# A change to a kernel

A Trainium2 kernel in Tile. Each change is traced through the code before it is run; then its result is given, and at the end why.

## The inputs

From the reference program:

~~~python
D_MODEL = 1024
BATCH = 1
SEQ = 2048
DEPTH = 1
DEC_BATCH = 1
DEC_SEQ = 64
PAST_LEN = 256
CHUNK = 64
D_MIX = D_MODEL
D_B = D_MIX // 4
POOL_WINDOWS = (2, 4, 8, 16)
N_POOL = len(POOL_WINDOWS)
POOL_GROUP = D_B // N_POOL
POOL_BUF = max(POOL_WINDOWS) - 1
HEAD_DIM = 64
N_HEADS_C = 4
D_C = N_HEADS_C * HEAD_DIM
Q_BLOCK = 128
K_BLOCK = 128
D_A = D_MIX - D_B - D_C
LRU_BLOCK = 64
N_LRU_BLOCKS = D_A // LRU_BLOCK
CONV_W = 4
LRU_C = 8.0
D_IN = 2 * D_A + D_B + 3 * D_C
SPLITS = (D_A, 2 * D_A, 2 * D_A + D_B, 2 * D_A + D_B + D_C, 2 * D_A + D_B + 2 * D_C)
D_FF = 256 * (-(-(8 * D_MODEL) // (3 * 256)))
EPS = 1e-6
kernel_name = "hymba_rglru_pool_stickbreaking_stream_step"
_first_inputs = setup_inputs
_narrow_inputs = setup_inputs
~~~

The reference program's inputs, by name, type and shape:

~~~text
x_prompt: float32 [1, 2048, 1024]
x_sample: float32 [1, 64, 1024]
cache_k: float32 [1, 1, 256, 4, 64]
cache_v: float32 [1, 1, 256, 4, 64]
state_conv: float32 [1, 1, 3, 512]
state_lru: float32 [1, 1, 512]
state_pool: float32 [1, 1, 15, 256]
attn_norm: float32 [1, 1024]
w_in: float32 [1, 1024, 2048]
conv_w: float32 [1, 4, 512]
conv_b: float32 [1, 512]
gate_a_w: float32 [1, 8, 64, 64]
gate_a_b: float32 [1, 8, 64]
gate_x_w: float32 [1, 8, 64, 64]
gate_x_b: float32 [1, 8, 64]
lru_lambda: float32 [1, 512]
pool_w: float32 [1, 4, 64, 64]
pool_scale: float32 [1, 256]
q_norm: float32 [1, 64]
k_norm: float32 [1, 64]
w_out: float32 [1, 1024, 1024]
ffn_norm: float32 [1, 1024]
w_gate: float32 [1, 1024, 2816]
w_up: float32 [1, 1024, 2816]
w_down: float32 [1, 2816, 1024]
~~~

## The kernel

This version passes the check below. Parts that the changes do not touch are left out, as marked.

~~~python
import math
from contextlib import contextmanager
PRM = {'accf': 2.0, 'aend': 0.0, 'alag': 15.0, 'alag0': 20.0, 'aspan': 4.0, 'att': 100.0, 'b_C': 5.0, 'b_K': 2.0, 'b_V': 2.0, 'b_aTh': 2.0, 'b_aTl': 2.0, 'b_hl': 1.0, 'b_ms': 2.0, 'b_om': 2.0, 'b_raw': 3.0, 'b_rbk': 1.0, 'b_vT': 1.0, 'b_vf': 3.0, 'b_vp': 2.0, 'b_vs': 2.0, 'b_x2': 2.0, 'b_xh': 3.0, 'b_xk': 3.0, 'b_xr': 3.0, 'b_xt': 2.0, 'cpos': 0.0, 'db': 1.0, 'ev': 0.0, 'fine': 1.0, 'ge': 0.0, 'gelb': 2.0, 'h2p': 3.0, 'lru': 100.0, 'md': 2.0, 'mhp': 0.0, 'mlast': 6.0, 'nmm': 3.0, 'nt': 100.0, 'o0': 'P0_P1_p0_G0_m0_A0_L0_R0_p1_S_l0_m1_B0_n0_A1_L1_l1_G1_R1_n1_b0_B1_A2_G2_G3_A3_R2_b1_X_Q0_Q1_R3_q0_u0_K0_q1_K1_u1_k0_k1_V_w0_w1', 'o1': 'A0_G0_A1_R0_G1_S_A2_R1_B0_G2_A3_R2_G3_B1_X_Q0_b0_R3_Q1_K0_q0_q1_u0_V_u1_K1_k0_w0_b1_k1_w1', 'o3': 'A0_G0_A1_R0_B0_G1_A2_R1_b0_G2_R2_G3_B1_A3_b1_R3', 'qlo': 1.0, 'sqb': 1.0, 'stt': 0.0, 'stt0': 2.0, 'vl': 1.0, 'vpp': 0.0, 'wd0': 1.0, 'wd1': 2.0, 'wl': 300.0, 'wm': 0.0, 'wod': 6.0, 'wok': 4.0, 'wsp': 100.0, 'xpl': 6.0, 'xrp': 0.0}
def prm(n,d):
    return type(d)(PRM.get(n,d))
from contextlib import ExitStack
import concourse.bass as bass
import concourse.tile as tile
from concourse import mybir
from concourse._compat import with_exitstack
F32 = mybir.dt.float32
F32R = mybir.dt.float32r
BF16 = mybir.dt.bfloat16
AF = mybir.ActivationFunctionType
ALU = mybir.AluOpType
AX = mybir.AxisListType
PSUM = bass.MemoryType.PSUM
DRAM = bass.MemoryType.DRAM
P = 128
D = 1024
KD = D // P
SEQ = 2048
NS = 64
T = SEQ + NS
PAST = 256
NH = 4
HD = 64
FF = 2816
NF = FF // P
EPS = 1e-6
GW = 512
NG = SEQ // GW
HIST = 3
PB = 15
SHIFT = 10.0
PAR = {}
_o = 0
for _n, _w in (("cw", 16), ("cb", 4), ("gab", 4), ("gxb", 4), ("lam", 4), ("h0", 4), ("sconv", 12),
               ("spool", 30), ("psc", 2), ("gn1", 8), ("invw", 2), ("cinv", 32), ("qn", 1), ("kn", 1)):
    PAR[_n] = (_o, _w)
    _o += _w
NPAR = _o
@with_exitstack
def hybrid_layer(ctx: ExitStack, tc: tile.TileContext, x_all, x_t, w_in, w_out, w_gu, w_dn, par, gates, poolw,
                 gn2, ident_in, cache_k, cache_v, y, new_k, new_v, o_conv, o_lru, o_pool):
    nc = tc.nc
    act, dve, gp, pe, sp = nc.scalar, nc.vector, nc.gpsimd, nc.tensor, nc.sync
    @contextmanager
    def hp(n, d=0):
        o = prm(n, d)
        if o > 0:
            with tc.high_priority(o):
                yield
        elif o < 0:
            old = tc.cur_priority
            tc.cur_priority = old - o
            try:
                yield
            finally:
                tc.cur_priority = tc.cur_priority + o
        else:
            yield
    def wrap(n, f):
        def g(*a, **k):
            with hp(n):
                return f(*a, **k)
        return g
    def mm(out, lhsT, rhs, start, stop):
        pe.matmul(out, lhsT, rhs, start=start, stop=stop)
    def mm3(out, lh, ll, rh, rl, start, stop):
        mm(out, lh, rh, start, False)
        mm(out, lh, rl, False, False)
        mm(out, ll, rh, False, stop)
    def rest(out, hi, src):
        gp.tensor_tensor(out, src, hi, ALU.subtract)
    dram = ctx.enter_context(tc.tile_pool(name="dram", bufs=1, space=DRAM))
    kscr = [dram.tile([NH, P, GW], F32, name=f"kscr{g}") for g in range(NG)]
    vscr = [dram.tile([GW, NH, P], F32, name=f"vscr{g}") for g in range(NG)]
    qscr = [dram.tile([NH, HD, 2, GW], F32, name=f"qscr{g}") for g in range(NG)]
    qkrow = [[[dram.tile([2, GW], F32, name=f"row{g}{w}{j}") for j in range(2)] for w in range(2)] for g in range(NG)]
    qkrow_s = [[dram.tile([2, NS], F32, name=f"rows{w}{j}") for j in range(2)] for w in range(2)]
    mix = [dram.tile([KD, P, GW], F32, name=f"mix{g}") for g in range(NG)]
    kscr_s = dram.tile([NH, P, PAST + NS], F32, name="kscr_s")
    vscr_s = dram.tile([PAST + NS, NH, P], F32, name="vscr_s")
    vtscr = [dram.tile([NH // 2, P, GW], F32, name=f"vtscr{g}") for g in range(NG)]
    vtscr_s = dram.tile([NH // 2, P, NS], F32, name="vtscr_s")
    qscr_s = dram.tile([NH, HD, 2, NS], F32, name="qscr_s")
    mix_s = dram.tile([KD, P, NS], F32, name="mix_s")
    wkept = {}
    xrow = [dram.tile([1, GW + (NS if g == 0 else 0)], F32, name=f"xrow{g}") for g in range(NG)]
    CH = [(i * 256, 256 + (NS if i == 3 else 0)) for i in range(SEQ // 256)]
    x1all = dram.tile([KD, P, T], F32, name="x1all")
    x1row = dram.tile([1, T], F32, name="x1row")
    wsc = [[dram.tile([P, 4, 512], F32, name=f"wsc{p}_{j}") for j in range(2)] for p in range(NF // 2)]
    BL = ("b11", "t2", "b21", "t1", "t3", "b22", "t4")
    hsc = [None] + [{b: dram.tile([P, 4, T // 6], F32, name=f"hsc{g}{b}") for b in BL} for g in (1, 2)]
    cp = ctx.enter_context(tc.tile_pool(name="cp", bufs=1))
    ident = cp.tile([P, P], F32, name="ident")
    mhalf = cp.tile([P, 4], F32, name="mhalf")
    gp.memset(mhalf, -0.5)
    ones = cp.tile([P, 1], F32, name="ones")
    gp.memset(ones, 1.0)
    gn2_sb = cp.tile([P, KD], F32, name="gn2_sb")
    TOK = [(t * P, P) for t in range(SEQ // P)] + [(SEQ, NS)]
    ENG = {"act": mybir.EngineType.Activation, "dve": mybir.EngineType.DVE, "pool": mybir.EngineType.Pool}
    @contextmanager
    def behind(*engines):
        with ExitStack() as es:
            ins = nc.cur_bb.bb.instructions
            for e in engines:
                for i in reversed(ins):
                    if i.engine == ENG[e]:
                        es.enter_context(tc.issue_after(i))
                        break
            yield
    def inv_rms(sm, ss, n, w):
        rs = sm.tile([P, 10], F32, name="rs")
        dve.tensor_scalar(rs[:n, :w], ss, 1.0 / D, EPS, ALU.mult, ALU.add)
        rs2 = sm.tile([P, 10], F32, name="rs2")
        gp.tensor_tensor(rs2[:n, :w], rs[:n, :w], mhalf[:n, 0:1].to_broadcast([n, w]), ALU.pow)
        return rs2
    psA = ExitStack()
    psum = psA.enter_context(tc.tile_pool(name="psA", bufs=2, space=PSUM))
    def ps_mm():
        return psum.tile([P, 512], F32, name="mm", tag="mm", bufs=prm("nmm", 3))
    def ps_st(k):
        if k == 0:
            return ps_mm()
        if k == 1:
            return ps_t().rearrange('p a b -> p (a b)')
        if k == 2:
            return psum.tile([P, GW], F32, name="z", tag="z", bufs=prm("nz", 2))
        return psum.tile([P, GW], F32, name="av", tag="av", bufs=1)
    def ps_g():
        return psum.tile([P, 512], F32, name="gm", tag="gm", bufs=1) if prm("gt", 0) else ps_mm()
    def ps_t():
        return psum.tile([P, 4, P], F32, name="tp", tag="tp", bufs=prm("ntp", 2))
    def ps_a():
        return psum.tile([P, 4, P], F32, name="ta", tag="ta", bufs=prm("nta", 0)) if prm("nta", 0) else ps_t()
    s2 = ExitStack()
    ws = s2.enter_context(tc.tile_pool(name="ws", bufs=2))
    ph = s2.enter_context(tc.tile_pool(name="ph", bufs=1))
    s1 = ExitStack()
    px = s1.enter_context(tc.tile_pool(name="px", bufs=3))
    pq = s1.enter_context(tc.tile_pool(name="pq", bufs=1))
    p1 = s1.enter_context(tc.tile_pool(name="p1", bufs=1))
    sm = s1.enter_context(tc.tile_pool(name="sm", bufs=4))
    pl = s1.enter_context(tc.tile_pool(name="pl", bufs=1))
    par_sb = p1.tile([P, NPAR], F32, name="par_sb")
    sp.dma_start(par_sb, par)
    def pv(name, a=None, b=None):
        o, w = PAR[name]
        return par_sb[:, o:o + w] if a is None else par_sb[:, o + a:o + (a + 1 if b is None else b)]
    gw = p1.tile([P, 2, 4, P], F32, name="gw")
    pw = p1.tile([P, 2, P], F32, name="pw")
    qn8 = p1.tile([P, 1], F32, name="qn8")
    dve.tensor_scalar(qn8, pv("qn"), HD ** -0.5, None, ALU.mult)
    sel = p1.tile([P, 2], F32, name="sel")
    gp.memset(sel, 0.0)
    for e in range(2):
        gp.memset(sel[e * HD:e * HD + HD, e:e + 1], 1.0)
    sp4 = p1.tile([P, 4], F32, name="sp4")
    sp8 = p1.tile([P, 4], F32, name="sp8")
    shift = p1.tile([P, 1], F32, name="shift")
    gp.memset(shift, -SHIFT)
    hconv = p1.tile([P, 4, HIST], F32, name="hconv")
    hpool = p1.tile([P, 2, PB], F32, name="hpool")
    hlru = p1.tile([P, 4], F32, name="hlru")
    for t_ in (hconv, hpool, hlru):
        gp.memset(t_, 0.0)
    st_conv = p1.tile([P, 2, 4, HIST], F32, name="st_conv")
    st_lru = p1.tile([P, 2, 4], F32, name="st_lru")
    st_pool = p1.tile([P, 2, 2, PB], F32, name="st_pool")
    def stage():
        return ws.tile([P, 1024], F32, name="stg", tag="stg", bufs=prm("b_st", 2))
    def wtile():
        return ws.tile([P, 2, 1024], F32R, name="w2", tag="w2", bufs=prm("b_w", 4))
    def wsplit(src, spec, on_dve=0, key=None, **ax):
        w2 = wtile()
        hi, lo = w2[:, 0, :], w2[:, 1, :]
        if key in wkept:
            with hp('wl'):
                sp.dma_start(w2.bitcast(F32), wkept[key])
        else:
            st = stage()
            with hp('wl'):
                sp.dma_start(st, src)
            with hp('wsp'):
                act.copy(hi, st)
                if on_dve:
# ... lines 191 to 193 left out
            if key is not None:
                wkept[key] = dram.tile([P, 2, 1024], F32, name=f"wk{key[0]}_{key[1]}")
                sp.dma_start(wkept[key], w2.bitcast(F32))
        return hi.rearrange(spec, **ax), lo.rearrange(spec, **ax)
    def load_consts():
# ... lines 199 to 202 left out
        na = sm.tile([P, 4], F32, name="sp_a")
        dve.tensor_scalar(na, lam, -1.0, None, ALU.mult)
        nm = sm.tile([P, 4], F32, name="sp_b")
        dve.tensor_tensor(nm, lam, na, ALU.min)
        e = sm.tile([P, 4], F32, name="sp_c")
        act.activation(e, nm, AF.Exp)
        d2 = sm.tile([P, 4], F32, name="sp_d")
        dve.tensor_scalar(d2, e, 2.0, None, ALU.add)
        dve.reciprocal(d2, d2)
        s = sm.tile([P, 4], F32, name="sp_e")
        dve.tensor_tensor(s, e, d2, ALU.mult)
        s2 = sm.tile([P, 4], F32, name="sp_f")
        dve.tensor_tensor(s2, s, s, ALU.mult)
        pol = sm.tile([P, 4], F32, name="sp_g")
# ... lines 217 to 228 left out
    WM = GW + NS
    def toks(g):
        r = [(g * 4 + t, t * P, P) for t in range(4)]
        if g == 0:
            r.append((16, GW, NS))
        return r
    hh_ = ph.tile([P, KD, GW + NS], F32R, name="hTh")
    hl_ = ph.tile([P, KD, GW + NS], F32R, name="hTl")
    for g in range(NG):
        hT[g] = (hh_, hl_)
    def xsq(src, n, ss):
        xt = px.tile([P, D], F32, name="xt", bufs=prm("b_xt", 2))
        sp.dma_start(xt[:n], src)
        act.activation(xt[:n], xt[:n], AF.Square, accum_out=ss)
    def XS_unit(g):
        ss = sm.tile([P, 4], F32, name="ss4x")
        src = x_all[g * GW:(g + 1) * GW, :].rearrange("(p t) d -> t p d", t=4)
        for t in range(4):
            xsq(src[t], P, ss[:, t:t + 1])
        rs = inv_rms(sm, ss, P, 4)
        sp.dma_start(xrow[g][0:1, :].rearrange("o (p t) -> (o p) t", t=4), rs[:, :4])
    def X_unit(g):
        rb = px.tile([P, WM], F32, name="rb", bufs=1)[:, :GW]
        sp.dma_start(rb, xrow[g][0:1, :].to_broadcast([P, GW]))
        for k in range(KD):
            xk = px.tile([P, WM], F32, name="xk", bufs=prm("b_xk", 4))[:, :GW]
            sp.dma_start(xk, x_t[k][:, g * GW:(g + 1) * GW])
            dve.scalar_tensor_tensor(xk, xk, pv("gn1", k), rb, ALU.mult, ALU.mult)
            act.copy(hh_[:, k, :GW], xk)
            (gp if k % 8 < prm("xpl", 0) else dve).tensor_tensor(hl_[:, k, :GW], xk, hh_[:, k, :GW], ALU.subtract)
    def leave(out, ps, g, a):
        if g == 0:
            dve.tensor_tensor(out, ps, rb0[0][:, a:a + ps.shape[-1]], ALU.mult)
        else:
            act.copy(out, ps)
    def qk_split(raw, n):
        hl = pq.tile([P, 2, GW], F32R, name="hl", bufs=prm("b_hl", 1))
        act.copy(hl[:, 0, :n], raw)
        (dve if prm("qlo", 0) else gp).tensor_tensor(hl[:, 1, :n], raw, hl[:, 0, :n], ALU.subtract)
        return hl
    def q_store(hl, n, j, dst):
        for e in range(2):
            sp.dma_start(dst[2 * j + e], hl[e * HD:e * HD + HD, :, :n].bitcast(F32))
    def k_store(hl, n, j, dst):
        for e in range(2):
            sp.dma_start(dst[2 * j + e].rearrange("(a d) t -> d a t", a=2), hl[e * HD:e * HD + HD, :, :n].bitcast(F32))
    def QK_parts(g, which, j):
        st = {}
        def mm_():
            raw = pq.tile([P, WM], F32, name="raw", bufs=prm("b_raw", 2))
            sq = pq.tile([P, WM], F32, name="sq", bufs=prm("b_sq", 1))
            for ps, a, b in inproj(g, which, j):
                leave(raw[:, a:b], ps[:, :b - a], g, a)
                act.activation(sq[:, a:b], raw[:, a:b] if g == 0 else ps[:, :b - a], AF.Square)
            st["raw"], st["sq"] = raw, sq
        def ev_():
            raw, sq = st["raw"], st["sq"]
            ps = ps_st(prm('stt0', 0) if g == 0 else prm('stt', 0))
            rs = sm.tile([P, 10], F32, name="rs4")
            rs2 = sm.tile([P, 10], F32, name="rs42")
            for t in range(4):
                mm(ps[:, t:8:4], sq[:, t:GW:4], sel, True, True)
            parts = [(P, 0, 8)]
            if g == 0:
                mm(ps[:NS, 8:10], sq[:, GW:WM], sel, True, True)
                parts.append((NS, 8, 10))
            for n, a, b in parts:
                dve.tensor_scalar(rs[:n, a:b], ps[:n, a:b], 1.0 / HD, EPS, ALU.mult, ALU.add)
                gp.tensor_tensor(rs2[:n, a:b], rs[:n, a:b], mhalf[:n, 0:1].to_broadcast([n, b - a]), ALU.pow)
            row = qkrow[g][which][j]
            sp.dma_start(row.rearrange("h (p t) -> p h t", t=4), rs2[:, :8].rearrange("p (h t) -> p h t", t=4))
            rb = pq.tile([P, WM], F32, name="rbk", bufs=prm("b_rbk", 1))
            for e in range(2):
                sp.dma_start(rb[e * HD:e * HD + HD, :GW], row[e:e + 1, :].to_broadcast([HD, GW]))
            W = GW
            if g == 0:
                W = WM
                row = qkrow_s[which][j]
                sp.dma_start(row.rearrange("h p -> p h"), rs2[:NS, 8:10])
                for e in range(2):
                    sp.dma_start(rb[e * HD:e * HD + HD, GW:], row[e:e + 1, :].to_broadcast([HD, NS]))
            st["rb"] = rb, W
        def fin_():
            raw, (rb, W) = st["raw"], st["rb"]
            dve.scalar_tensor_tensor(raw[:, :W], raw[:, :W], qn8 if which == 0 else pv("kn"), rb[:, :W],
                                     ALU.mult, ALU.mult)
            for (a, n, t0, first) in [(0, GW, g * GW, True)] + ([(GW, NS, SEQ, False)] if g == 0 else []):
                hl = qk_split(raw[:, a:a + n], n)
                if which == 0:
                    q_store(hl, n, j, qscr[g] if first else qscr_s)
                else:
                    sp.dma_start(new_k[j * P:(j + 1) * P, t0:t0 + n], raw[:, a:a + n])
                    k_store(hl, n, j, kscr[g] if first else kscr_s[:, :, PAST:])
        def fin():
            with behind("act", "dve", "pool"):
                fin_()
        return mm_, wrap("ev", ev_), fin
    dm = p1.tile([P, P], F32, name="dm")
    em = p1.tile([P, P], F32, name="em")
    e0 = p1.tile([1, P], F32, name="e0")
    vlast = p1.tile([1, 256], F32, name="vlast")
    clast = p1.tile([1, 256], F32, name="clast")
    gp.memset(em, 0.0)
    gp.memset(e0, 0.0)
    gp.memset(e0[:, 0:1], 1.0)
    def shift_consts():
        dve.tensor_scalar(dm[:, 0:1], ident[:, 0:1], -1.0, None, ALU.mult)
        dve.tensor_tensor(dm[:, 1:], ident[:, :P - 1], ident[:, 1:], ALU.subtract)
        dve.tensor_copy(em[:, 0:1], ident[:, P - 1:])
        sp.dma_start(clast, cache_v[PAST - 1:PAST, :])
    def v_store(tp, vf, n, prev, dst):
        D = tp.rearrange("p a b -> p (a b)")[:n, 256:]
        mm(D, dm[:n, :n], flat(vf[:n]), True, prev is None)
        if prev is not None:
            mm(D, (em if prev.shape[0] > 1 else e0)[:, :n], prev, False, True)
        D = D.rearrange("p (h d) -> p h d", h=NH)
        vs = pq.tile([P, NH, 2, HD], F32R, name="vs", bufs=prm("b_vs", 2))
        act.copy(vs[:n, :, 0, :], D)
        dve.tensor_tensor(vs[:n, :, 1, :], D, vs[:n, :, 0, :], ALU.subtract)
        sp.dma_start(dst, vs[:n].rearrange("p h a d -> p h (a d)").bitcast(F32))
    vprev = [None]
    def flat(t):
        return t.rearrange("p h d -> p (h d)")
    def ev_v(g, ps, ti, c0, n, rs=None):
        vf = pq.tile([P, NH, HD], F32, name="vf", bufs=prm("b_vf", 3))
        if rs is None:
            act.copy(flat(vf[:n]), ps[:n])
        else:
            act.activation(flat(vf[:n]), ps[:n], AF.Copy, scale=rs)
        r0, _ = TOK[ti]
        sp.dma_start(new_v[r0:r0 + n, :], flat(vf[:n]))
        tp = ps_t()
        for j in range(2):
            pe.transpose(tp[:, j, :n], flat(vf[:n, 2 * j:2 * j + 2]), ident[:n, :n])
        vT = pq.tile([P, 2, P], F32, name="vT", bufs=prm("b_vT", 1))
        act.copy(vT[:, :, :n], tp[:, :2, :n])
        dst = vtscr_s if ti == 16 else vtscr[g][:, :, c0:c0 + n]
        sp.dma_start(dst.rearrange("j p t -> p j t"), vT[:, :, :n])
        if ti == 16:
            v_store(tp, vf, n, clast, vscr_s[PAST:PAST + NS])
            return
        v_store(tp, vf, n, vlast if c0 == 0 and g else flat(vprev[0]) if c0 else None, vscr[g][c0:c0 + n])
        vprev[0] = vf
        if c0 == GW - P and g < NG - 1:
            sp.dma_start(vlast, flat(vf[n - 1:n]))
    def cache_unit():
        prev = None
        for t in range(2):
            kc = pq.tile([P, WM], F32, name="raw", bufs=prm("b_raw", 2))[:, :PAST]
            sp.dma_start(kc, cache_k[t])
            k_store(qk_split(kc, PAST), PAST, t, kscr_s[:, :, :PAST])
            vc = pq.tile([P, NH, HD], F32, name="vf", bufs=prm("b_vf", 3))
            sp.dma_start(flat(vc), cache_v[t * P:(t + 1) * P, :])
            v_store(ps_t(), vc, P, prev, vscr_s[t * P:(t + 1) * P])
            prev = flat(vc)
    def V_w(on_dve=0):
        return [wsplit(w_in[2, :, kh * 1024:(kh + 1) * 1024], "p (k e) -> p k e", k=4, on_dve=on_dve, key=(2, kh))
                for kh in range(2)]
    def V_unit(g):
        hi, lo = hT[g]
        w = V_w()
        for (ti, c0, n) in toks(g):
            ps = ps_mm()
            for kk in range(KD):
                wh, wl = w[kk // 4]
                mm3(ps[:n, :256], hi[:, kk, c0:c0 + n], lo[:, kk, c0:c0 + n], wh[:, kk % 4, :], wl[:, kk % 4, :],
                    kk == 0, kk == KD - 1)
            with hp('ev'):
                ev_v(g, ps[:, :256], ti, c0, n)
    def chunks(g):
        return [(0, 288), (288, 576)] if g == 0 else [(0, 512)]
    wcnt = [-1]
    def inproj(g, wi, part):
        hi, lo = hT[g]
        wcnt[0] += 1
        wh, wl = wsplit(w_in[wi, :, part * 1024:(part + 1) * 1024], "p (k e) -> p k e", k=8,
                        on_dve=prm('wd0', 0) <= wcnt[0] < prm('wd1', 0), key=(wi, part))
        res = []
        for (a, b) in chunks(g):
            ps = ps_mm()
            for k in range(KD):
                mm3(ps[:, :b - a], wh[:, k, :], wl[:, k, :], hi[:, k, a:b], lo[:, k, a:b], k == 0, k == KD - 1)
            res.append((ps, a, b))
        return res
    SW = 2 * PB + WM
    LB = {"gel": prm("gelb", 2), "d": prm("db", 1), "sqt": prm("sqb", 1), "xa": 2, "xc": 2, "r": 2, "i": 2}
    def lt(name, w=WM, dt=F32, bufs=1):
        return pl.tile([P, SW], dt, name=name, tag=name, bufs=LB.get(name, 1))[:, :w]
    def evac_seg(g, dst, h, ps, a, b):
        if a < GW:
            e = min(b, GW)
            leave(dst[:, h + a:h + e], ps[:, 0:e - a], g, a)
        if b > GW:
            s = max(a, GW)
            leave(dst[:, 2 * h + s:2 * h + b], ps[:, s - a:b - a], g, s)
    def segs(g, h):
        r = [(0, GW, h)]
        if g == 0:
            r.append((GW, WM, 2 * h))
        return r
    def mix_store(g, k, yv):
        sp.dma_start(mix[g][k], yv[:, :GW])
        if g == 0:
            sp.dma_start(mix_s[k], yv[:, GW:WM])
    def LRU_parts(g, c):
        W = WM if g == 0 else GW
        st = {}
        def pa_():
            xa = lt("xa", WM + 2 * HIST, bufs=2)
            dve.tensor_copy(xa[:, :HIST], hconv[:, c, :])
            if g == 0:
                dve.tensor_copy(xa[:, GW + HIST:GW + 2 * HIST], pv("sconv", c * HIST, (c + 1) * HIST))
            for ps, a, b in inproj(g, 3 + c, 0):
                evac_seg(g, xa, HIST, ps, a, b)
            if g < NG - 1:
                dve.tensor_copy(hconv[:, c, :], xa[:, GW:GW + HIST])
            else:
                dve.tensor_copy(st_conv[:, 0, c, :], xa[:, GW:GW + HIST])
            if g == 0:
                dve.tensor_copy(st_conv[:, 1, c, :], xa[:, WM + HIST:WM + 2 * HIST])
            xc = lt("xc")
            for (a, b, h) in segs(g, HIST):
                s = a + h - HIST
                act.activation(xc[:, a:b], xa[:, s:s + b - a], AF.Identity, bias=pv("cb", c), scale=pv("cw", c * 4))
                for j in range(1, 4):
                    dve.scalar_tensor_tensor(xc[:, a:b], xa[:, s + j:s + j + b - a], pv("cw", c * 4 + j), xc[:, a:b],
                                             ALU.mult, ALU.add)
            st['xc'] = xc
        def pg_():
            gel = lt("gel")
            for ps, a, b in inproj(g, 3 + c, 1):
                if g == 0:
                    gc = lt("sqt")
                    leave(gc[:, a:b], ps[:, :b - a], g, a)
                    ps = gc[:, a:]
                act.activation(gel[:, a:b], ps[:, :b - a], AF.Square)
                dve.scalar_tensor_tensor(gel[:, a:b], gel[:, a:b], 1.0 / 0.044715, ps[:, :b - a], ALU.add, ALU.mult)
                act.activation(gel[:, a:b], gel[:, a:b], AF.Sigmoid, scale=2.0 * 0.044715 * math.sqrt(2.0 / math.pi))
                dve.tensor_tensor(gel[:, a:b], gel[:, a:b], ps[:, :b - a], ALU.mult)
            st['gel'] = gel
        def pb_():
            xc, gel = st['xc'], st['gel']
            r = lt("r")
            i = lt("i")
            for gi, (dst, bias) in enumerate(((r, "gab"), (i, "gxb"))):
                for (a, b) in chunks(g):
                    ps = ps_g()
                    mm(ps[:, :b - a], gw[:, gi, c, :], xc[:, a:b], True, True)
                    act.activation(dst[:, a:b], ps[:, :b - a], AF.Sigmoid, bias=pv(bias, c))
            r, i, xc, gel = (v[:, :W] for v in (r, i, xc, gel))
            lructx = hp('lru'); lructx.__enter__()
            d = lt("d")[:, :W]
            act.activation(d, r, AF.Sigmoid, bias=shift, scale=sp8[:, c:c + 1])
            act.activation(r, r, AF.Tanh, scale=sp4[:, c:c + 1])
            sq = lt("sqt")[:, :W]
            dve.tensor_scalar(d, d, 0.5 * math.exp(SHIFT), 0.5, ALU.mult, ALU.add)
            dve.scalar_tensor_tensor(sq, r, 1.0, d, ALU.add, ALU.mult)
            dve.scalar_tensor_tensor(d, sq, 2.0, d, ALU.subtract, ALU.mult)
            gp.tensor_tensor(i, i, xc, ALU.mult)
            act.activation(sq, r, AF.Sqrt)
            dve.scalar_tensor_tensor(sq, sq, -2.0, d, ALU.mult, ALU.mult)
            dve.scalar_tensor_tensor(d, r, 2.0, d, ALU.mult, ALU.mult)
            dve.tensor_scalar(d, d, 1.0, None, ALU.add)
            dve.tensor_tensor(i, i, sq, ALU.mult)
            h = r
            for (a, b, _) in segs(g, 0):
                init = hlru[:, c:c + 1] if a == 0 else pv("h0", c)
                dve.tensor_tensor_scan(h[:, a:b], d[:, a:b], i[:, a:b], init, ALU.mult, ALU.add)
            dst = hlru[:, c:c + 1] if g < NG - 1 else st_lru[:, 0, c:c + 1]
            dve.tensor_copy(dst, h[:, GW - 1:GW])
            if g == 0:
                dve.tensor_copy(st_lru[:, 1, c:c + 1], h[:, WM - 1:WM])
            dve.tensor_tensor(h, h, gel, ALU.mult)
            mix_store(g, c, h)
            lructx.__exit__(None, None, None)
        return pa_, pg_, pb_
    def POOL_parts(g, j):
        st = {}
        def pa_():
            W = WM if g == 0 else GW
            L = SW if g == 0 else GW + PB
            u = lt("xa", SW, bufs=2)
            dve.tensor_copy(u[:, :PB], hpool[:, j, :])
            if g == 0:
                dve.tensor_copy(u[:, GW + PB:GW + 2 * PB], pv("spool", j * PB, (j + 1) * PB))
            for ps, a, b in inproj(g, 7, j):
                evac_seg(g, u, PB, ps, a, b)
            dst = hpool[:, j, :] if g < NG - 1 else st_pool[:, 0, j, :]
            dve.tensor_copy(dst, u[:, GW:GW + PB])
            if g == 0:
                dve.tensor_copy(st_pool[:, 1, j, :], u[:, SW - PB:SW])
            def shadd(dst, src, r0, r1, sh, lo):
                (dve if prm('sh', 0) else gp).tensor_tensor(dst[r0:r1, lo:L], src[r0:r1, lo:L], src[r0:r1, lo - sh:L - sh], ALU.add)
            A = lt("r", SW)
            S = lt("i", SW)
            if j == 0:
                shadd(S, u, 0, 64, 1, 1)
                shadd(A, u, 64, P, 1, 1)
                shadd(S, A, 64, P, 2, 3)
            else:
                B = lt("d", SW)
                shadd(A, u, 0, P, 1, 1)
                shadd(B, A, 0, P, 2, 3)
                shadd(S, B, 0, 64, 4, 7)
                shadd(A, B, 64, P, 4, 7)
                shadd(S, A, 64, P, 8, 15)
            d = lt("xc")
            for (a, b, h) in segs(g, PB):
                dve.scalar_tensor_tensor(d[:, a:b], S[:, a + h:b + h], pv("invw", j), u[:, a + h:b + h],
                                         ALU.mult, ALU.subtract)
            if g == 0:
                dve.tensor_tensor(d[:, :16], S[:, PB:PB + 16], pv("cinv", j * 16, (j + 1) * 16), ALU.mult)
                dve.tensor_tensor(d[:, :16], d[:, :16], u[:, PB:PB + 16], ALU.subtract)
            st['d'], st['A'] = d, A
        def pb_():
            d, yv = st['d'], st['A']
            for (a, b) in chunks(g):
                ps = ps_g()
                mm(ps[:, :b - a], pw[:, j, :], d[:, a:b], True, True)
                act.activation(yv[:, a:b], ps[:, :b - a], AF.Copy, scale=pv("psc", j))
            mix_store(g, 4 + j, yv)
        return pa_, pb_
    s_att = ExitStack()
    pa = s_att.enter_context(tc.tile_pool(name="pa", bufs=2, side="right"))
    zero1 = pa.tile([P, 1], F32, name="zero1", bufs=1)
    gp.memset(zero1, 0.0)
    def att_qtile(q2, n, K, w, dg, carry):
        z = psum.tile([P, GW], F32, name="z", tag="z", bufs=prm("nz", 2))
        mm(z[:n, :w], q2[:, 0, :], K[:, :w], True, False)
        mm(z[:n, :w], q2[:, 1, :], K[:, :w], False, True)
        om = z
        act.activation(om[:n, :w], z[:n, :w], AF.Sigmoid, scale=-1.0)
        C = pa.tile([P, GW], F32, name="C", bufs=prm("b_C", 5))
        if dg:
            dve.tensor_tensor_scan(C[:n, w - dg:w][:, ::-1], om[:n, w - dg:w][:, ::-1], ident[:n, :dg][:, ::-1], 0.0,
                                   ALU.mult, ALU.add)
            w, carry = w - dg, C[:n, w - dg:w - dg + 1]
        if w:
            dve.tensor_tensor_scan(C[:n, :w][:, ::-1], om[:n, :w][:, ::-1], zero1[:n].to_broadcast([n, w]), carry,
                                   ALU.mult, ALU.add)
        return C, C[:n, 0:1]
    def att_out(av, h, n, q2, vsrc, dst):
        vt = q2[:HD, 0, :n].bitcast(F32)
        sp.dma_start(vt, vsrc[h // 2, (h % 2) * HD:(h % 2) * HD + HD, :])
        t1 = pa.tile([P, GW], F32, name="om", bufs=prm("b_om", 2))
        dve.tensor_tensor(t1[:HD, :n], av[HD:P, :n], vt, ALU.add)
        dve.tensor_tensor(t1[:HD, :n], av[:HD, :n], t1[:HD, :n], ALU.add)
        sp.dma_start(dst[6 + h // 2, (h % 2) * HD:(h % 2) * HD + HD, :], t1[:HD, :n])
    def ATT_units(g):
        us = []
        for h in range(NH):
            st = {}
            for c in range(g, -1, -1):
                def ld(h=h, c=c, st=st):
                    if c == g:
                        st["q"] = pa.tile([P, 2, GW], F32R, name="q2", bufs=prm("b_q2", 2))
                        for e in range(2):
                            sp.dma_start(st["q"][e * HD:e * HD + HD].bitcast(F32), qscr[g][h])
                        st["carry"] = [0.0] * 4
                    st["K"] = pa.tile([P, GW], F32R, name="K", bufs=prm("b_K", 2))
                    sp.dma_start(st["K"].bitcast(F32), kscr[c][h])
                    st["V"] = pa.tile([P, 4, P], F32R, name="V", bufs=prm("b_V", 2))
                    sp.dma_start(st["V"].bitcast(F32), vscr[c][:, h, :].rearrange("(t p) e -> p t e", p=P))
                def u(pr, h=h, c=c, st=st, ld=ld):
                    if pr == 0:
                        ld()
                        if c == g:
                            st["av"] = psum.tile([P, GW], F32, name="av", tag="av", bufs=1)
                    q2, av, K, V = st["q"], st["av"], st["K"], st["V"]
                    aTh = pa.tile([P, 4, 256], F32R, name="aTh", bufs=prm("b_aTh", 2))
                    aTl = pa.tile([P, 4, 256], F32R, name="aTl", bufs=prm("b_aTl", 2))
# ... lines 600 to 617 left out
                    if c == 0 and pr == 1:
                        att_out(av, h, GW, q2, vtscr[g], mix[g])
                if prm("fine", 1):
                    us += [lambda u=u: u(0), lambda u=u: u(1)]
                else:
                    us.append(lambda u=u: (u(0), u(1)))
        return us
    def ATT_sample(h):
        n, w = NS, PAST + NS
        q2 = pa.tile([P, 2, GW], F32R, name="q2", bufs=prm("b_q2", 2))
        for e in range(2):
            sp.dma_start(q2[e * HD:e * HD + HD, :, :n].bitcast(F32), qscr_s[h])
        K = pa.tile([P, GW], F32R, name="K", bufs=prm("b_K", 2))
        sp.dma_start(K[:, :w].bitcast(F32), kscr_s[h])
        V = pa.tile([P, 4, P], F32R, name="V", bufs=prm("b_V", 2))
        sp.dma_start(V[:, :2, :].bitcast(F32), vscr_s[:PAST, h, :].rearrange("(t p) e -> p t e", p=P))
        sp.dma_start(V[:NS, 2, :].bitcast(F32), vscr_s[PAST:, h, :])
        av = psum.tile([P, GW], F32, name="av", tag="av", bufs=1)
        at, _ = att_qtile(q2[:, :, :n], n, K, w, NS, 0.0)
        tp = ps_a()
        aTh = pa.tile([P, 4, 256], F32R, name="aTh", bufs=prm("b_aTh", 2))
        aTl = pa.tile([P, 4, 256], F32R, name="aTl", bufs=prm("b_aTl", 2))
# ... lines 640 to 661 left out
    def X_Q(g):
        us = []
        xs = []
        def first():
            xs.extend(X_unit(g))
            for u in xs:
                u()
        us.append((prm('wx',5.0), first))
        for which in range(3):
            us.append((prm('wq',11.0), lambda which=which: QKV_unit(g, which)))
        return us
    WT = {"A": 5.2, "G": 5.1, "R": 0.9, "B": 5.2, "b": 0.4, "X": 1.0, "S": 0.0,
          "Q": 5.2, "K": 5.2, "q": 0.2, "k": 0.2, "P": 5.2, "L": 5.2, "p": 0.2, "l": 0.2, "u": 0.2, "w": 0.2, "m": 0.2, "n": 0.2, "V": 10.5}
    def IN(g):
# ... lines 676 to 681 left out
        if g < NG - 1:
            qk.update({n: [QK_parts(g + 1, w, j) for j in range(2)] for w, n in enumerate("QK")})
        o = "o0" if g == 0 else "o3" if g == NG - 1 else "o1"
        o = PRM[o].replace("_", " ")
        for tok in o.split():
            k = tok[0]
# ... lines 688 to 691 left out
            elif k == "X":
                f = wrap('nt', lambda: X_unit(g + 1))
            elif k == "S":
                f = lambda: XS_unit(g + 1)
# ... lines 696 to 703 left out
    def ATT(g):
        us = [(1.0 / (1 + prm('fine', 1)), wrap('att', u)) for u in ATT_units(g)]
        if g == 0:
            us += [(0.5, wrap('att', lambda h=h: ATT_sample(h))) for h in range(NH)]
        return us
    def X_first():
        ws_, xs = [], []
        for i in range(4):
            st = stage() if i < 2 else px.tile([P, 1024], F32, name="xt", bufs=prm("b_xt", 2))
            xp = pa.tile([P, 2, GW], F32, name="q2" if i < 2 else "aTh", tag="q2" if i < 2 else "aTh", bufs=prm("b_q2", 2))
# ... lines 714 to 725 left out
        xs_ = pa.tile([P, KD, NS], F32, name="K", tag="K", bufs=prm("b_K", 2))
# ... lines 727 to 729 left out
        acc = [psum.tile([P, 512], F32, name=t, tag=t, bufs=b) for t, b in
               (("tp", prm("ntp", 2)), ("tp", prm("ntp", 2)), ("z", prm("nz", 2)), ("z", prm("nz", 2)), ("av", 1))]
        sums = [pl.tile([P, SW], F32, name=t, tag=t, bufs=LB[t])[:, :GW] for t in ("r", "i")]
        wh = wl = None
        W = []
        for k in range(KD):
            i = k // 2
            if k % 4 == 0:
                w2 = wtile()
                wh, wl = w2[:, 0, :], w2[:, 1, :]
            if k < 2 or k % 2 == 0:
                a, b = (k % 4) * 256, 256 if k < 2 else 512
                s_ = ws_[i][:, k * 256:k * 256 + 256] if k < 2 else ws_[i]
                act.copy(wh[:, a:a + b], s_)
                dve.tensor_tensor(wl[:, a:a + b], s_, wh[:, a:a + b], ALU.subtract)
            w = slice((k % 4) * 256, (k % 4) * 256 + 256)
            W.append((wh[:, w], wl[:, w]))
            xk = xs[i][:, k % 2, :]
            act.activation(hh_[:, k, :GW], xk, AF.Copy, scale=pv("gn1", k))
            dve.scalar_tensor_tensor(hl_[:, k, :GW], xk, pv("gn1", k), hh_[:, k, :GW], ALU.mult, ALU.subtract)
            sq = sums[k % 2] if k < 2 else pl.tile([P, SW], F32, name="xa", tag="xa", bufs=LB["xa"])[:, :GW]
# ... lines 751 to 756 left out
            for t in range(4):
                cs = slice(t * P, t * P + P)
                mm3(acc[t][:, :256], hh_[:, k, cs], hl_[:, k, cs], W[k][0], W[k][1], k == 0, k == KD - 1)
        ps = ps_mm()
        rs = []
        rb = px.tile([P, WM], F32, name="rb", bufs=1)
# ... lines 763 to 771 left out
        sg = pl.tile([P, SW], F32, name="xa", tag="xa", bufs=LB["xa"])[:, :GW].rearrange("p (k t) -> p k t", k=KD)
# ... lines 773 to 775 left out
        sq = pl.tile([P, SW], F32, name="sqt", tag="sqt", bufs=LB["sqt"])[:, :GW].rearrange("p (k t) -> p k t", k=KD)
        act.activation(sq, xs_, AF.Square)
        ssm = sm.tile([P, NS], F32, name="ssm", bufs=1)
# ... lines 779 to 786 left out
        for j, (ti, c0, n) in enumerate(toks(0)):
            with hp('ev'):
                ev_v(0, acc[j][:, :256], ti, c0, n, rss[:n, 0:1] if j == 4 else rs[1][:, j:j + 1])
    X_first()
    load_consts()
    if prm('cpos', 0) == 0:
        cache_unit()
    dense, starts = [], []
    for g in range(NG):
        starts.append(sum(w for w, _ in dense))
        for w, f, tok in IN(g):
            dense.append((w, f))
            if g == 0 and tok == 'G1' and prm('cpos', 0) == 1:
                dense.append((0.0, cache_unit))
            if g == 0 and tok[0] in "plmn":
                starts[0] = sum(w for w, _ in dense)
    alag = prm("alag", 0.0)
    starts.append(sum(w for w, _ in dense))
    atts = []
    att3 = ATT(NG - 1)
    cut = prm("cut", 16)
    for g in range(NG):
        us = ATT(g) if g < NG - 1 else att3[:cut * (1 + prm('fine', 1))]
        tot = sum(w for w, _ in us)
        f = 0.0
        a0 = starts[g] + (prm('alag0', 15.0) if g == 0 else alag)
        a1 = starts[g + 1] + (prm("aspan", 0.0) if g < NG - 1 else prm("aend", 0.0))
        for w, u in us:
            atts.append((a0 + (a1 - a0) * f / tot, u))
# ... lines 816 to 829 left out
    def M_split(ci):
# ... lines 831 to 834 left out
        for j in range(KD // 2):
            js = slice(2 * j, 2 * j + 2)
            ms = ws.tile([P, 2, 320], F32, name="stg", tag="stg", bufs=prm("b_st", 2))
            sp.dma_start(ms[:, :, :256], mix[g][js, :, c0:c0 + 256].rearrange("k p t -> p k t"))
            if n > 256:
                sp.dma_start(ms[:, :, 256:], mix_s[js].rearrange("k p t -> p k t"))
            with hp('mhp'):
              act.copy(hh_[:, js, off:off + n], ms[:, :, :n])
            with hp('mhp'):
              dve.tensor_tensor(hl_[:, js, off:off + n], ms[:, :, :n], hh_[:, js, off:off + n], ALU.subtract)
    for ci in range(prm("mpre", 1)):
        M_split(ci)
    po = s2.enter_context(tc.tile_pool(name="po", bufs=1))
    wo = []
    for k in range(KD):
        st = stage()
        sp.dma_start(st, w_out[:, k, :])
        if k < prm("wok", 4):
            w2 = wtile()
            hi, lo = w2[:, 0, :], w2[:, 1, :]
        else:
            hi = po.tile([P, 1024], F32R, name=f"woh{k}")
            lo = po.tile([P, 1024], F32R, name=f"wol{k}")
        act.copy(hi, st)
        if k >= prm("wod", 8):
            dve.tensor_tensor(lo, st, hi, ALU.subtract)
        else:
# ... lines 862 to 864 left out
    def OUT(ci, last=None):
# ... lines 866 to 869 left out
        sa = po.tile([P, 320], F32, name="sa", bufs=2) if ci < 7 else last.tile([P, 320], F32, name="sa7")
        for d in range(KD):
            if d == prm('md', 2) and ci < prm('mlast', 5):
                M_split(ci + 1)
            if d == 4 and pend:
                pend.pop(0)()
            if d % 2 == 0:
                xr = po.tile([P, 2, 320], F32, name="xr", bufs=prm("b_xr", 2))
                ds_ = slice(d, d + 2)
                sp.dma_start(xr[:, :, :256], x_t[ds_, :, t0:t0 + 256].rearrange("k p t -> p k t"))
                if n > 256:
                    sp.dma_start(xr[:, :, 256:], x_t[ds_, :, SEQ:].rearrange("k p t -> p k t"))
            ps = ps_mm()
            cs = slice(d * P, d * P + P)
            for k in range(KD):
                wh, wl = wo[k]
                mm3(ps[:, :n], wh[:, cs], wl[:, cs], hh_[:, k, off:off + n], hl_[:, k, off:off + n],
                    k == 0, k == KD - 1)
            xd = xr[:, d % 2, :n]
            with hp('xrp'):
                dve.tensor_tensor(xd, ps[:, :n], xd, ALU.add)
            if d == 0:
                act.activation(sa[:, :n], xd, AF.Square)
            else:
                sq = po.tile([P, 320], F32, name="sq2", bufs=prm("b_sq2", 1))
# ... lines 895 to 900 left out
        def stat(ps=None, po=po):
            ps = ps_t().rearrange("p a b -> p (a b)") if ps is None else ps
            ss = po.tile([P, 4], F32, name="ss2", bufs=2)
# ... lines 904 to 914 left out
    outs = [(20.0, lambda ci=ci: OUT(ci)) for ci in range(6)]
    merge(outs, att3[cut * (1 + prm('fine', 1)):])
    s_att.close()
    pr2 = ctx.enter_context(tc.tile_pool(name="pr2", bufs=1, side="right"))
    GT = T // 3
    HT = GT // 2
    HB = {k: (pr2.tile([P, 4, HT], F32R, name="h" + k), pr2.tile([P, 4, HT], F32R, name="l" + k))
          for k in BL}
    def H2_row(gi):
        rb = pr2.tile([P, GT], F32, name="rb2")
        sp.dma_start(rb, x1row[0:1, gi * GT:(gi + 1) * GT].to_broadcast([P, GT]))
        return rb
    def H2(gi, k, rb, pool_lo):
        xh = pr2.tile([P, 2, GT], F32, name="xh", bufs=prm("b_xh2", 1))
# ... lines 929 to 933 left out
        def put(name, src):
            h, l = HB[name]
            act.copy(h[:, k, :], src)
            cnt[0] += 1
            (gp if cnt[0] % 7 < pool_lo else dve).tensor_tensor(l[:, k, :], src, h[:, k, :], ALU.subtract)
# ... lines 939 to 962 left out
    pf = ctx.enter_context(tc.tile_pool(name="pf", bufs=1))
    psF = ctx.enter_context(tc.tile_pool(name="psF", bufs=1, space=PSUM))
    def ps_gu():
        return psF.tile([P, 512], F32, name="gu", tag="gu", bufs=5)
    def raw():
        return pf.tile([P, 512], F32, name="x5", bufs=prm("b_x5", 8))
    def parts(src):
        w = pf.tile([P, 2, 512], F32R, name="w", bufs=prm("b_wg", 7))
        act.copy(w[:, 0, :], src)
        rest(w[:, 1, :], w[:, 0, :], src)
        return w
    def wsum(gi, p, j):
        def load(src):
            r = raw()
            sp.dma_start(r, src)
            return r
        def blk(e, h):
            return load(w_gu[2 * p + e, :, j, h * 512:h * 512 + 512])
        W = {}
# ... lines 982 to 1002 left out
    def hstage():
        flop[0] ^= 1
        return pr2.tile([P, 2, GT], F32, name="xh") if flop[0] else pf.tile([P, 2, GT], F32, name="xg")
# ... lines 1006 to 1018 left out
    def H2_load(gi, n):
        st = hstage().rearrange("p a t -> p (a t)").rearrange("p (k t) -> p k t", k=4)
        sp.dma_start(st, hsc[gi][n])
        h, l = HB[n]
        act.copy(h, st)
        (gp if BL.index(n) % 2 else dve).tensor_tensor(l, st, h, ALU.subtract)
    def prod(W, b):
        ps = ps_gu()
        hh, hl = HB[b]
        for k in range(4):
            cs = slice(k * P, k * P + P)
            mm3(ps[:, :HT], W[:, 0, cs], W[:, 1, cs], hh[:, k, :], hl[:, k, :], k == 0, k == 3)
        return ps[:, :HT]
    def tmp(name, n=1):
        return pf.tile([P, HT], F32, name=name, bufs=n)
# ... lines 1034 to 1054 left out
    def gate(gi, p):
        s = [pf.tile([P, GT], F32, name="s", bufs=3) for _ in range(2)]
        def use(i, x, y):
            o = s[i // 2][:, (i % 2) * HT:(i % 2) * HT + HT]
            dve.tensor_tensor(o, x, y, ALU.add)
            act.activation(o, o, AF.Silu)
        seven(wsum(gi, p, 0), use)
        return s
    def up(gi, p, s):
        res = []
        for e in range(2):
            res.append((pf.tile([P, GT], F32R, name="ah", bufs=2), pf.tile([P, GT], F32R, name="al", bufs=2)))
        def use(i, x, y):
            cs = slice((i % 2) * HT, (i % 2) * HT + HT)
            o = s[i // 2][:, cs]
            v = tmp("v", 2)
            dve.tensor_tensor(v, x, y, ALU.add)
            dve.tensor_tensor(o, o, v, ALU.mult)
            ah, al = res[i // 2]
            act.copy(ah[:, cs], o)
            dve.tensor_tensor(al[:, cs], o, ah[:, cs], ALU.subtract)
        seven(wsum(gi, p, 1), use)
        acts[p] = res
    for gi in range(3):
        c0 = gi * GT
        acc = pf.tile([P, KD, GT], F32, name="acc")
        chs = [(0, HT), (HT, GT)]
        def DN(p, extra=()):
            extra = list(extra)
            for half in range(2):
                w = pf.tile([P, 2, 1024], F32R, name="wd", bufs=2)
# ... lines 1086 to 1092 left out
                for d in range(4 * half, 4 * half + 4):
# ... lines 1094 to 1096 left out
                    for (a, b) in chs:
                        ps = psF.tile([P, 512], F32, name="dn", tag="dn", bufs=3)
# ... lines 1099 to 1123 left out
def kernel(**inputs):
# ... lines 1125 to 1133 left out
    def cols(c0, n):
        return w_in[:, :, c0:c0 + n].transpose(1, 0, 2)
# ... lines 1136 to 1149 left out
    def put(name, v):
        o, w = PAR[name]
        par[:, o:o + w] = v.reshape(P, w)
# ... lines 1153 to 1196 left out
    for n, v in ins.items():
        arrays[f"in_{n}"] = v
        args.append(nc.dram_tensor(f"in_{n}", v.shape, _mybir.dt.float32, kind="ExternalInput").ap())
    for n, s in outs:
        args.append(nc.dram_tensor(f"out_{n}", s, _mybir.dt.float32, kind="ExternalOutput").ap())
# ... lines 1202 to 1214 left out
~~~

## The check

Each version is built for the chip and then run in the instruction-level simulator with its race detector on. The run must end, and the outputs must be finite and agree with the reference within bounds. A version can fail by a data race, a semaphore race, a deadlock, NaN or inf, wrong values, a read of memory that it has not written, or a refusal by the build. The simulator fills memory that was never written with NaN and refuses most reads of bytes that still belong to an earlier tile. Tile gives a tile its slot at its first write; tiles of one tag take their slots in the order in which the code first writes them, while other ready work may be reordered; a deadlock over slots is found when the kernel is built. The race detector takes semaphore waits and drains, with what follows from them, as order. Queue order serves between TensorE's matmuls and transposes, except in the row-tile case below; on another engine it does not order a compute instruction's write after an earlier compute instruction's read, whatever the distance. It also counts as data races, when nothing orders them, two engines on one PSUM bank and 32-partition quadrant, reads included; two matmuls from different row tiles of one tiling mode into one bank and quadrant; and two Pool instructions in which different Q7 cores both read or both write the same 16 partitions, the cores being counted from each operand's start partition. A wait on an engine's compute instruction covers its earlier compute instructions. Most reads of SBUF or PSUM bytes last written under another tensor's name are refused, padding included.

## Change 1, to the kernel above

~~~diff
--- before.py
+++ after.py
@@ -1,6 +1,6 @@
 import math
 from contextlib import contextmanager
-PRM = {'accf': 2.0, 'aend': 0.0, 'alag': 15.0, 'alag0': 20.0, 'aspan': 4.0, 'att': 100.0, 'b_C': 5.0, 'b_K': 2.0, 'b_V': 2.0, 'b_aTh': 2.0, 'b_aTl': 2.0, 'b_hl': 1.0, 'b_ms': 2.0, 'b_om': 2.0, 'b_raw': 3.0, 'b_rbk': 1.0, 'b_vT': 1.0, 'b_vf': 3.0, 'b_vp': 2.0, 'b_vs': 2.0, 'b_x2': 2.0, 'b_xh': 3.0, 'b_xk': 3.0, 'b_xr': 3.0, 'b_xt': 2.0, 'cpos': 0.0, 'db': 1.0, 'ev': 0.0, 'fine': 1.0, 'ge': 0.0, 'gelb': 2.0, 'h2p': 3.0, 'lru': 100.0, 'md': 2.0, 'mhp': 0.0, 'mlast': 6.0, 'nmm': 3.0, 'nt': 100.0, 'o0': 'P0_P1_p0_G0_m0_A0_L0_R0_p1_S_l0_m1_B0_n0_A1_L1_l1_G1_R1_n1_b0_B1_A2_G2_G3_A3_R2_b1_X_Q0_Q1_R3_q0_u0_K0_q1_K1_u1_k0_k1_V_w0_w1', 'o1': 'A0_G0_A1_R0_G1_S_A2_R1_B0_G2_A3_R2_G3_B1_X_Q0_b0_R3_Q1_K0_q0_q1_u0_V_u1_K1_k0_w0_b1_k1_w1', 'o3': 'A0_G0_A1_R0_B0_G1_A2_R1_b0_G2_R2_G3_B1_A3_b1_R3', 'qlo': 1.0, 'sqb': 1.0, 'stt': 0.0, 'stt0': 2.0, 'vl': 1.0, 'vpp': 0.0, 'wd0': 1.0, 'wd1': 2.0, 'wl': 300.0, 'wm': 0.0, 'wod': 6.0, 'wok': 4.0, 'wsp': 100.0, 'xpl': 6.0, 'xrp': 0.0}
+PRM = {'accf': 2.0, 'aend': 0.0, 'alag': 15.0, 'alag0': 20.0, 'aspan': 4.0, 'att': 100.0, 'b_C': 5.0, 'b_K': 2.0, 'b_V': 2.0, 'b_aTh': 2.0, 'b_aTl': 2.0, 'b_hl': 1.0, 'b_ms': 2.0, 'b_om': 2.0, 'b_raw': 3.0, 'b_rbk': 1.0, 'b_vT': 1.0, 'b_vf': 3.0, 'b_vp': 2.0, 'b_vs': 2.0, 'b_x2': 2.0, 'b_xh': 3.0, 'b_xk': 3.0, 'b_xr': 3.0, 'b_xt': 2.0, 'cpos': 0.0, 'db': 1.0, 'ev': 0.0, 'fine': 1.0, 'ge': 0.0, 'gelb': 2.0, 'h2p': 3.0, 'lru': 100.0, 'md': 2.0, 'mhp': 0.0, 'mlast': 6.0, 'nmm': 2.0, 'nz': 3.0, 'nt': 100.0, 'o0': 'P0_P1_p0_G0_m0_A0_L0_R0_p1_S_l0_m1_B0_n0_A1_L1_l1_G1_R1_n1_b0_B1_A2_G2_G3_A3_R2_b1_X_Q0_Q1_R3_q0_u0_K0_q1_K1_u1_k0_k1_V_w0_w1', 'o1': 'A0_G0_A1_R0_G1_S_A2_R1_B0_G2_A3_R2_G3_B1_X_Q0_b0_R3_Q1_K0_q0_q1_u0_V_u1_K1_k0_w0_b1_k1_w1', 'o3': 'A0_G0_A1_R0_B0_G1_A2_R1_b0_G2_R2_G3_B1_A3_b1_R3', 'qlo': 1.0, 'sqb': 1.0, 'stt': 0.0, 'stt0': 2.0, 'vl': 1.0, 'vpp': 0.0, 'wd0': 1.0, 'wd1': 2.0, 'wl': 300.0, 'wm': 0.0, 'wod': 6.0, 'wok': 4.0, 'wsp': 100.0, 'xpl': 6.0, 'xrp': 0.0}
 def prm(n,d):
     return type(d)(PRM.get(n,d))
 from contextlib import ExitStack
~~~

### Trace

1. One hunk, the `PRM` line. `'nmm'` goes from 3.0 to 2.0, so tag `mm` in pool `psA` has two slots. `'nz': 3.0` is new, so tag `z` has three slots where `prm("nz", 2)` gave two. No shape, index, operand, instruction or explicit semaphore changes.

2. Does PSUM still fit? The Trainium skill, "PSUM — Partial Sum Buffer", gives 8 banks of 2 KiB per partition. Each tile is 512 fp32, 2048 bytes. Before: mm 3 + tp 2 + z 2 + av 1 = 8. After: 2 + 2 + 3 + 1 = 8 banks, 16384 of 16384 bytes. `gt` and `nta` are absent from `PRM`, so `gm` and `ta` are not allocated.

3. Do the `z` sites agree on `bufs`? `ps_st(2)`, `att_qtile` and `acc` in `X_first` all use `prm("nz", 2)`; `type(d)` makes it the integer 3. A third slot loosens reuse, and each `z` tile begins with a `start=True` matmul.

4. Deadlock is the open question: can a third `mm` tile need a slot while two wait on work behind it? `inproj` with g = 0 has `chunks` (0, 288) and (288, 576): 24 matmuls into slot 0, 24 into slot 1, then `return res`. Both slots are full, but no third `ps_mm()` precedes the readers. In `mm_` they are the `leave` calls (DVE, needs `rb0[0]`); in `pa_`, `evac_seg`. For g = 1 to 3 one tile is live.

5. Can a reader's destination slot be what stalls? `pg_` at g = 0 calls `gc = lt("sqt")` per chunk with one slot. Chunk 2's `leave` needs chunk 1's `gc` released, after `dve.tensor_tensor(gel[:, a:b], gel[:, a:b], ps[:, :b - a], ALU.mult)`; that chain needs no new `mm` tile.

6. Longer-lived destinations: `raw` has 3 slots. In `o0`: Q0, Q1 take two; K0 takes the third, K1 comes after `u0`. If `u0` is the `fin` of Q0, its release depends on `q0`, whose statistic tile is `ps_st(2)`, tag `z`. In `o1`, `stt` = 0 sends `ev_` to `ps_mm()`. `sq` has one slot, and the order is Q0, b0, R3, Q1, K0, q0. Taken literally, Q1's `act.activation(sq[:, a:b], ps..., AF.Square)` needs Q0's `sq` released, and that comes from the `sel` matmuls in `q0`.

7. Counting slots there: Q0's tile is freed once `raw` and `sq` are written; b0 and R3 free theirs after their activations. If token Q is `mm_`, Q1's tile stays held for its Square (slot 0), K0's tile likewise (slot 1), and `q0` needs a third `mm` slot. Three slots would resolve this, two would not. The token dispatch is left out (lines 688 to 691, 696 to 703), so the mapping has to be tested against printed facts.

8. `WT` gives Q, K weight 5.2 and q, k, u, w weight 0.2. Each (which, j) has three tokens, Q/q/u and K/k/w, matching `return mm_, wrap("ev", ev_), fin` in order. The heavy weight fits `mm_`. Is this consistent with the passing version? `raw`: Q0, Q1, K0 fill three slots before `u0`; `'b_raw': 3.0` fits exactly. `b_sq` is absent from `PRM`, so `bufs=prm("b_sq", 1)` is 1. `rbk` has one slot with order q0, q1, u0: q1's `rb` write waits on u0, which needs only Q0's `raw`, `rb` and `hl`, but `behind` queues it after the last ACT, DVE and Pool instructions, those of q1. Those are the `tensor_scalar` and `pow`, not the `rb` DMA, so they need q1's PSUM tile and Q1's `sq`, both obtainable.

9. With three slots: Q1 and K0 held, q0 takes the third, frees `sq`; Q1's Square runs and frees its tile; q1 takes a slot, frees `sq`; K0's Square runs. This completes. With two slots, tiles of tag `mm` are first written in code order: Q1, K0, q0. Q1's release needs its Square, which reads `ps` for g ≥ 1 and needs the `sq` slot. K0's Square needs `sq` after Q1's. The `sq` slot is released by q0's `mm(ps[:, t:8:4], sq[:, t:GW:4], sel, True, True)`, which needs an `mm` slot. The cycle closes in `IN(1)`, projecting group 2.

10. Does `IN(0)` stall earlier? `o0` projects group 1, so `ev_` also uses `ps_mm()`, correcting step 6. Order: Q0, Q1, R3, q0, u0, K0, q1. Only Q1 is held; R3 and q0 pass through the other slot. K0 is then held and q1 takes the free one. K1, k0 behave alike. No cycle there.

11. Remaining: `V_unit` and `OUT` hold one tile at a time in the printed lines; the rest of `X_first` and `OUT` is left out.

12. Weighing: space fits and no access changes. The slot cycle of step 9 holds on every schedule, given the token mapping inferred in step 8. The forecast is a deadlock over `mm` and `sq` slots, found at build.

Verdict before the run: it deadlocks (chance of passing: 5 in 100).

### Result

The version deadlocked.

~~~text
DeadlockException: Deadlock detected!
Tile stg_7762 (needed by I-7763, InstDMACopy from kernel.py::838) is waiting for a slot of tag 'stg' (without tag= or offset=, a tile's tag is its name) of pool 'ws' (bufs=2); all of that tag's slots are held by stg_7754, stg_7758.
Tile xk_5179 (needed by I-5180, InstDMACopy from kernel.py::255) is waiting for a slot of tag 'xk' (without tag= or offset=, a tile's tag is its name) of pool 'px' (bufs=3); all of that tag's slots are held by xk_5164, xk_5169, xk_5174.
Tile sq_3684 (needed by I-3713, InstActivation from kernel.py::282) is waiting for a slot of tag 'sq' (without tag= or offset=, a tile's tag is its name) of pool 'pq' (bufs=1); all of that tag's slots are held by sq_3587.
Tile xa_4510 (needed by I-4511, InstTensorCopy from kernel.py::438) is waiting for a slot of tag 'xa' (without tag= or offset=, a tile's tag is its name) of pool 'pl' (bufs=2); all of that tag's slots are held by xa_4258, xa_4326.
Tile mm_3826 (needed by I-3829, InstMatmult from kernel.py::69) is waiting for a slot of tag 'mm' (without tag= or offset=, a tile's tag is its name) of pool 'psA' (bufs=2); all of that tag's slots are held by mm_3687, mm_3758.
Tile w2_4295 (needed by I-4296, InstDMACopy from kernel.py::183) is waiting for a slot of tag 'w2' (without tag= or offset=, a tile's tag is its name) of pool 'ws' (bufs=4); all of that tag's slots are held by w2_3858, w2_3860, w2_4104, w2_4260.
Tile C_4156 (needed by I-4157, InstTensorScalarPtr from kernel.py::567) is waiting for a slot of tag 'C' (without tag= or offset=, a tile's tag is its name) of pool 'pa' (bufs=5); all of that tag's slots are held by C_4037, C_4047, C_4065, C_4078, C_4143.
If the tiles on a line above must be live at the same time, raise bufs= for their tag or give some of them another tag.
  line 1202, in kernel: with _tile.TileContext(nc, schedule_with_timeline_sim=True) as tc:
~~~

## Trying a fix

Step 9 found it: K0's Square, I-3713, lacks the `sq` slot held by sq_3587; mm_3826 is q0's statistic tile, with mm_3687 and mm_3758 likely those of Q1 and K0. A repair must place q0 before K0 in `o1`, as `o0` does, keeping both new counts.

~~~diff
--- before.py
+++ after.py
@@ -1,5 +1,5 @@
 import math
 from contextlib import contextmanager
-PRM = {'accf': 2.0, 'aend': 0.0, 'alag': 15.0, 'alag0': 20.0, 'aspan': 4.0, 'att': 100.0, 'b_C': 5.0, 'b_K': 2.0, 'b_V': 2.0, 'b_aTh': 2.0, 'b_aTl': 2.0, 'b_hl': 1.0, 'b_ms': 2.0, 'b_om': 2.0, 'b_raw': 3.0, 'b_rbk': 1.0, 'b_vT': 1.0, 'b_vf': 3.0, 'b_vp': 2.0, 'b_vs': 2.0, 'b_x2': 2.0, 'b_xh': 3.0, 'b_xk': 3.0, 'b_xr': 3.0, 'b_xt': 2.0, 'cpos': 0.0, 'db': 1.0, 'ev': 0.0, 'fine': 1.0, 'ge': 0.0, 'gelb': 2.0, 'h2p': 3.0, 'lru': 100.0, 'md': 2.0, 'mhp': 0.0, 'mlast': 6.0, 'nmm': 2.0, 'nz': 3.0, 'nt': 100.0, 'o0': 'P0_P1_p0_G0_m0_A0_L0_R0_p1_S_l0_m1_B0_n0_A1_L1_l1_G1_R1_n1_b0_B1_A2_G2_G3_A3_R2_b1_X_Q0_Q1_R3_q0_u0_K0_q1_K1_u1_k0_k1_V_w0_w1', 'o1': 'A0_G0_A1_R0_G1_S_A2_R1_B0_G2_A3_R2_G3_B1_X_Q0_b0_R3_Q1_K0_q0_q1_u0_V_u1_K1_k0_w0_b1_k1_w1', 'o3': 'A0_G0_A1_R0_B0_G1_A2_R1_b0_G2_R2_G3_B1_A3_b1_R3', 'qlo': 1.0, 'sqb': 1.0, 'stt': 0.0, 'stt0': 2.0, 'vl': 1.0, 'vpp': 0.0, 'wd0': 1.0, 'wd1': 2.0, 'wl': 300.0, 'wm': 0.0, 'wod': 6.0, 'wok': 4.0, 'wsp': 100.0, 'xpl': 6.0, 'xrp': 0.0}
+PRM = {'accf': 2.0, 'aend': 0.0, 'alag': 15.0, 'alag0': 20.0, 'aspan': 4.0, 'att': 100.0, 'b_C': 5.0, 'b_K': 2.0, 'b_V': 2.0, 'b_aTh': 2.0, 'b_aTl': 2.0, 'b_hl': 1.0, 'b_ms': 2.0, 'b_om': 2.0, 'b_raw': 3.0, 'b_rbk': 1.0, 'b_vT': 1.0, 'b_vf': 3.0, 'b_vp': 2.0, 'b_vs': 2.0, 'b_x2': 2.0, 'b_xh': 3.0, 'b_xk': 3.0, 'b_xr': 3.0, 'b_xt': 2.0, 'cpos': 0.0, 'db': 1.0, 'ev': 0.0, 'fine': 1.0, 'ge': 0.0, 'gelb': 2.0, 'h2p': 3.0, 'lru': 100.0, 'md': 2.0, 'mhp': 0.0, 'mlast': 6.0, 'nmm': 2.0, 'nz': 3.0, 'nt': 100.0, 'o0': 'P0_P1_p0_G0_m0_A0_L0_R0_p1_S_l0_m1_B0_n0_A1_L1_l1_G1_R1_n1_b0_B1_A2_G2_G3_A3_R2_b1_X_Q0_Q1_R3_q0_u0_K0_q1_K1_u1_k0_k1_V_w0_w1', 'o1': 'A0_G0_A1_R0_G1_S_A2_R1_B0_G2_A3_R2_G3_B1_X_Q0_b0_R3_Q1_q0_K0_q1_u0_V_u1_K1_k0_w0_b1_k1_w1', 'o3': 'A0_G0_A1_R0_B0_G1_A2_R1_b0_G2_R2_G3_B1_A3_b1_R3', 'qlo': 1.0, 'sqb': 1.0, 'stt': 0.0, 'stt0': 2.0, 'vl': 1.0, 'vpp': 0.0, 'wd0': 1.0, 'wd1': 2.0, 'wl': 300.0, 'wm': 0.0, 'wod': 6.0, 'wok': 4.0, 'wsp': 100.0, 'xpl': 6.0, 'xrp': 0.0}
 def prm(n,d):
     return type(d)(PRM.get(n,d))
~~~

Q1 holds one `mm` slot and q0 takes the other, which frees Q0's `sq` and then Q1's tile. K0 and q1 repeat this, and K1 with k0 already stands in that order. `raw` still needs three slots and PSUM stays at 8 banks. The order holds for `IN(1)` and `IN(2)`. The remaining risk is a left-out line in the attention units or `OUT` that needs a third `mm` tile. Chance of passing: 88 in 100.

The patched version passed the check.

The run confirms that moving q0 before K0 in `o1` clears the deadlock with `'nmm': 2.0` and `'nz': 3.0` kept; the patched version was not run on a chip. It cures the fault and gives up K0's projection ahead of q0. "K0's Square, I-3713" is false: after mm_3687 come 24 matmuls, a `leave` and Q1's Square, I-3713. "must place" is too strong: `'stt'` could choose another tag for q0's tile.

## Why change 1 failed

The rule is the check's: tiles of one tag are first written in code order. A cycle closes when every slot of a tag is held by tiles whose release needs a later tile of the same tag. Before the change, `'nmm': 3.0` left q0 a slot beside the two waiting projections. The `stg`, `xk`, `xa`, `w2` and `C` lines are likely work stalled behind the cycle.

On a chip. The build stops while the instructions are being ordered, so no program exists and nothing reaches a chip.

The trace in hindsight. The forecast of a deadlock was right, and step 9 decided it. Step 6 is false where it gives q0 in `o0` a statistic tile of tag `z`: `o0` projects group 1, so with `'stt': 0.0` that tile comes from `ps_mm()`, as step 10 itself corrects. Step 8 is wrong to count an ACT instruction among those of q1: the printed `ev_` issues none, so the last ACT instruction before u0 is not one of q1. Neither slip changes the forecast. Steps 6 to 10 rested on the token mapping inferred in step 8, the dispatch being left out; both results fit it. The message names no group, but the patched version passed with `o0` unchanged, which bears out the clearing of `IN(0)` in step 10 and puts the fault in the order of `o1`. Of `IN(1)` and `IN(2)`, which share that order, `IN(1)` comes first. Step 11 rested on left-out lines of `X_first` and `OUT`; the pass shows no deadlock there. The 8 banks of step 2 stand.

To carry over. When a change lowers `bufs` for a tag, walk the code's issue order and count the tiles of that tag whose readers wait on a slot of another tag. Then check whether the instruction that frees that other slot needs a tile of the reduced tag, directly or through what it waits for.
